# A change to a kernel

A Trainium2 kernel in raw Bass. Each change is traced through the code before it is run; then its result is given, and at the end why.

## The inputs

From the reference program:

~~~python
D_MODEL = 1024
BATCH = 1
SEQ = 512
DEPTH = 2
GRID_W = 64
CTX_LEN = 256
N_MIXERS = 3
N_MOD = 9
D_FF = 2816
EPS = 1e-6
N_FOURIER_GROUPS = 4
D_CONV = D_MODEL
CONV_K = 31
N_HEADS = 16
HEAD_DIM = D_MODEL // N_HEADS
WIN_R = 8
WIN_C = 16
Q_BLOCK_C = 16
K_BAND_C = 32
N_COL_BLOCKS = GRID_W // Q_BLOCK_C
NEG_INF = -1e30
N_LAYERS_A = len(range(0, DEPTH, N_MIXERS))
N_LAYERS_B = len(range(1, DEPTH, N_MIXERS))
N_LAYERS_C = len(range(2, DEPTH, N_MIXERS))
kernel_name = "hybrid_fnet_conformer_natten_prefix_dit"
_drawn_inputs = setup_inputs
def setup_inputs(seed: int = 0) -> dict:
    key = jax.random.key(seed)
    ks = jax.random.split(key, 24)
    D = D_MODEL
    def nrm(k, shape, s):
        return jax.random.normal(k, shape, jnp.float32) * s
    return {
        "x": nrm(ks[0], (BATCH, SEQ, D), 1.0),
        "c": nrm(ks[1], (BATCH, D), 1.0),
        "ctx": nrm(ks[2], (BATCH, CTX_LEN, D), 1.0),
        "c_ctx": nrm(ks[3], (D,), 1.0),
        "w_mod": nrm(ks[4], (DEPTH, D, N_MOD * D), 0.5 * D ** -0.5),
        "b_mod": nrm(ks[5], (DEPTH, N_MOD * D), 0.02),
        "w_ff_in": nrm(ks[6], (DEPTH, 2, D, 2 * D_FF), D ** -0.5),
        "w_ff_out": nrm(ks[7], (DEPTH, 2, D_FF, D), D_FF ** -0.5),
        "fnet_w_out": nrm(ks[8], (N_LAYERS_A, D, D), D ** -0.5),
        "fnet_b_out": nrm(ks[9], (N_LAYERS_A, D), 0.02),
        "conv_w_in": nrm(ks[10], (N_LAYERS_B, D, 2 * D_CONV), D ** -0.5),
        "conv_b_in": nrm(ks[11], (N_LAYERS_B, 2 * D_CONV), 0.02),
        "conv_w_dw": nrm(ks[12], (N_LAYERS_B, CONV_K, D_CONV), CONV_K ** -0.5),
        "conv_b_dw": nrm(ks[13], (N_LAYERS_B, D_CONV), 0.02),
        "conv_ln_g": 1.0 + nrm(ks[14], (N_LAYERS_B, D_CONV), 0.02),
        "conv_ln_b": nrm(ks[15], (N_LAYERS_B, D_CONV), 0.02),
        "conv_w_out": nrm(ks[16], (N_LAYERS_B, D_CONV, D), D_CONV ** -0.5),
        "conv_b_out": nrm(ks[17], (N_LAYERS_B, D), 0.02),
        "na_w_qkv": nrm(ks[18], (N_LAYERS_C, D, 3 * D), D ** -0.5),
        "na_q_gain": 1.0 + nrm(ks[19], (N_LAYERS_C, HEAD_DIM), 0.02),
        "na_k_gain": 1.0 + nrm(ks[20], (N_LAYERS_C, HEAD_DIM), 0.02),
        "na_rpb": nrm(ks[21], (N_LAYERS_C, N_HEADS, 2 * WIN_R - 1, 2 * WIN_C - 1), 0.1),
        "na_w_o": nrm(ks[22], (N_LAYERS_C, D, D), D ** -0.5),
    }
def setup_inputs(seed=0):
    import zlib
    import numpy as np
    out = dict(_drawn_inputs(seed))
    spreads = {}
    factors = {'fnet_b_out': 8.0,
     'conv_b_in': 8.0,
     'conv_b_dw': 8.0,
     'conv_ln_g': 8.0,
     'conv_ln_b': 8.0,
     'conv_b_out': 8.0}
    for name, (base, spread) in spreads.items():
        noise = np.random.default_rng([zlib.crc32(name.encode()), seed]).standard_normal(out[name].shape)
        drawn = base * np.exp(spread * noise) if base else spread * noise
        out[name] = __import__('jax').numpy.asarray(drawn.astype(out[name].dtype))
    for name, factor in factors.items():
        out[name] = (out[name] * factor).astype(out[name].dtype)
    return out
~~~

## The kernel

This version passes the check below. Parts that the changes do not touch are left out, as marked.

~~~python
from contextlib import ExitStack
import numpy as np
import concourse.bass as bass
from concourse import mybir
F32 = mybir.dt.float32
F32R = mybir.dt.float32r
ALU = mybir.AluOpType
ACT = mybir.ActivationFunctionType
P = 128
EPS = 1e-6
# ... lines 11 to 17 stand in the diff
    TC = T // P
    FF = w_ff_out.shape[2]
    NI = FF // (2 * P)
    TAPS = conv_w_dw.shape[1]
# ... lines 22 to 25 left out
    NMU = NV * D // MU
    GW = D // N_GROUPS
    assert T == 512 and D == 1024 and FF == NI * 2 * P and NI % 2 == 1 and GW == 2 * P
    HEAD = 4
    ROWS = 2 * NMU
# ... lines 31 to 42 left out
    def before(ch, taps, less=0):
        return sum(len(t) - less for t in taps[:ch])
    TERMS = 4
    FFA, FNET, FFB, FFC, CONV, FFD = range(6)
    FF_PHASE = [FFA, FFB, FFC, FFD]
    seen = [0, 0, 0]
    def place(b, n=1):
        seen[b] += n
        return b, seen[b] - n
    UP, DOWN, DOWN_LAST, FIRST = {}, {}, {}, {}
    WO_UNITS = {}
    x_, y_, z_ = 0, 1, 2
    FIRST[FFA] = [place(x_), place(y_)]
    for ph, f in ((FFA, 0), (FNET, None), (FFB, 1), (FFC, 2), (CONV, None), (FFD, 3)):
        nxt = ph + 1
        if f is not None:
            place(x_, NI - 1), place(y_, NI - 1)
            UP[f] = FIRST[ph]
            DOWN[f] = place(z_, NI - 1)
            DOWN_LAST[f] = place(x_)
            x_, y_, z_ = y_, z_, x_
# ... lines 64 to 79 stand in the diff
                               (FFC, CONV, KD * (NI + 1)), (CONV, FFD, len(PROJ))):
        HB[nxt] = HB[prev] + updates
    HN = [1, 2, 3, 4, 6]
    NORM_MOD = [4, 4, 6, 6, 7]
    NORM_FF = {1: 0, 3: 1, 4: 2}
    NORM_PROJ = {2: FNET, 6: CONV}
    HALF_ADDS = KD - 2
    HT = T // 2
    HALF = [slice(0, HT), slice(HT, T)]
    def last_round_h(f):
        return HB[FF_PHASE[f]] + KD * (NI - 1)
    def h_ready(n, hf, o):
        if n in NORM_FF:
            return last_round_h(NORM_FF[n]) + KD * hf + o + 1
        first = HB[NORM_PROJ[n]]
        return first + o + 1 if o < KD - 2 else first + KD - 2 + 2 * hf + (o - KD + 2) + 1
# ... lines 96 to 101 stand in the diff
    IN_ORDER = list(range(KD))
    OUT_ORDER = [(2 * hf + t, half) for hf in range(2) for half in range(2) for t in range(2)]
    OUT_BY_ACT = [0, 1, 2, 3, 5, 7]
    ctx = ExitStack()
    with ctx:
        def sb(name, shape, dt=F32):
            return ctx.enter_context(nc.sbuf_tensor(name, shape, dt))
        def sem(name):
            return ctx.enter_context(nc.semaphore(name))
        h = sb("h", [P, KD, T])
        a_hi = sb("a_hi", [P, KD, T], F32R)
        a_lo = sb("a_lo", [P, KD, T], F32R)
        p_hi = sb("p_hi", [P, 2, 2, T], F32R)
        p_lo = sb("p_lo", [P, 2, 2, T], F32R)
        w_hi = [sb(f"w_hi{b}", [P, 16, P], F32R) for b in range(3)]
        w_lo = [sb(f"w_lo{b}", [P, 16, P], F32R) for b in range(3)]
        raw_pair = [sb(f"raw_pair{s}", [P, 16, 2, P]) for s in range(2)]
        raw_down = sb("raw_down", [P, 16, P])
# ... lines 120 to 123 left out
        tmp_a = sb("tmp_a", [P, 2, T])
        tmp_b = sb("tmp_b", [P, 2, T])
        tmp_c = sb("tmp_c", [P, 2, T])
        sq_sum = sb("sq_sum", [P, T])
# ... lines 128 to 150 left out
        y_hi = p_hi[:].rearrange("p a b n -> p (a b) n")
        y_lo = p_lo[:].rearrange("p a b n -> p (a b) n")
# ... lines 153 to 163 left out
        C_COL, B_IN, B_DW, LN_G, LN_B, B_OUT, B_FNET = 0, 8, 24, 32, 40, 48, 56
        ps = [ctx.enter_context(nc.psum_tensor(f"bank{b}", [P, 512], F32)) for b in range(8)]
        TOK_BANK, RSTD_BANK, MEAN_BANK, MOD_BANK, Y_SUM_BANK = 4, 5, 6, 7, 7
        HEAD_BANK = {2: 2, 3: 3}
        HALF_BANK = {1: (3, 5), 2: (4, 5), 3: (3, 5), 4: (3, 5), 6: (4, 5)}
        def tok_bank(n, hf):
            return ps[HALF_BANK[n][hf]][:, 0:2]
        def half_tmp(k):
# ... lines 172 to 178 stand in the diff
        s_head_in = [sem(f"head_half_loaded{n}") for n in range(2 * HEAD)]
        s_pair_in = [sem(f"pair_loaded{s}") for s in range(2)]
        s_down_in = sem("down_loaded")
# ... lines 182 to 191 left out
        s_w = [sem(f"w_ready{b}") for b in range(3)]
# ... lines 193 to 200 left out
        s_mod = sem("mod_ready")
# ... lines 202 to 225 left out
        s_half_rb = [sem(f"half_rstd_broadcast{hf}") for hf in range(2)]
        s_half_t = [sem(f"half_normed_ready{hf}") for hf in range(2)]
        s_half_hi = [sem(f"half_a_hi_ready{hf}") for hf in range(2)]
        s_rstd_copy = sem("rstd_copied")
        s_half_a = [sem(f"half_a_ready{hf}") for hf in range(2)]
        s_spec = sem("spectrum_ready")
# ... lines 232 to 237 stand in the diff
        s_cgu = sem("conv_in_ready")
        s_sig = sem("sigmoid_ready")
        s_u = sem("conv_u_ready")
# ... lines 241 to 263 left out
        def _(sp):
            def load_pair(pair, cols0, cols1):
                dst = raw_pair[pair % 2][:].rearrange("p (s k) j n -> p s k (j n)", s=2)
                sp.dma_start(dst[:, 0], cols0).then_inc(s_pair_in[pair % 2], 16)
                sp.dma_start(dst[:, 1], cols1).then_inc(s_pair_in[pair % 2], 16)
# ... lines 269 to 286 left out
            def mod_loads(unit, layer, col):
                for half, src in enumerate(mod_unit(layer, col)):
                    sp.wait_ge(s_mod_mac, unit * 8 - 24 + 4 * (half + 1))
                    sp.dma_start(raw_mod[:, half], src).then_inc(s_mod_in[half], 16)
            for t in range(TC):
                sp.dma_start(x_rows[:, t], x[0, t * P:(t + 1) * P, :]).then_inc(s_x_in, 16)
            def head_load(unit):
                for half, src in enumerate(mod_unit(0, unit * MU)):
                    sp.dma_start(head_rows[unit][:, 4 * half:4 * half + 4], src).then_inc(
# ... lines 296 to 298 left out
            sp.wait_ge(s_h, KD)
            head_load(3)
            sp.wait_ge(s_mod_mac, KD)
            head_load(1)
            sp.wait_ge(s_head_sum, 1)
            ff_pair(0, 0, 0)
            sp.wait_ge(s_head_sum, 2)
            for half, src in enumerate(mod_unit(0, HEAD * MU)):
                sp.dma_start(raw_mod[:, half], src).then_inc(s_mod_in[half], 16)
            sp.wait_ge(s_mod_mac, 2 * KD)
            ff_pair(0, 1, 1)
            def converted(unit):
                sp.wait_ge(s_w[unit[0]], unit[1] + 1)
            def ff_step(f, i, unit, layer, col, load_up):
                if load_up is not None:
                    sp.wait_ge(s_w[UP[f][1][0]], i + (UP[f][1][1] + 1))
                    load_up()
                if not isinstance(i, int) or i > 0:
                    sp.wait_ge(s_w[DOWN[f][0]], i + DOWN[f][1])
# ... lines 318 to 324 stand in the diff
            def feed_forward(f, next_pairs):
                first = PAIR[FF_PHASE[f]]
                u0 = FF_UNIT0[f]
                if u0 is not None:
                    layer, j0 = layer_unit(u0 + 1)
                    ff_step(f, 0, u0 + 1, layer, j0 * MU, lambda: ff_pair(f, 2, first + 2))
# ... lines 331 to 333 left out
                else:
                    ff_step(f, 0, None, 0, 0, lambda: ff_pair(f, 2, first + 2))
# ... lines 336 to 341 left out
                with sp.Fori(0, LOOP_STEPS[f]) as r:
                    for odd in range(2):
                        step(r * 2 + (1 + odd), odd, f < 3)
                for i in range(1 + 2 * LOOP_STEPS[f], NI - 2):
                    step(i, (i - 1) % 2, i < UNIT_STEPS[f])
                for n, i in enumerate((NI - 2, NI - 1)):
# ... lines 348 to 350 left out
                        la, j = layer_unit(unit)
                        ff_step(f, i, unit, la, j * MU, load_up)
# ... lines 353 to 360 stand in the diff
            for q in range(2):
                converted(WO_UNITS[FNET][2 * q])
                converted(WO_UNITS[FNET][2 * q + 1])
                ff_pair(1, q, PAIR[FFB] + q)
            feed_forward(1, [lambda: ff_pair(2, 0, PAIR[FFC]), lambda: ff_pair(2, 1, PAIR[FFC] + 1)])
            feed_forward(2, [lambda: conv_pair(0, PAIR[CONV]), lambda: conv_pair(1, PAIR[CONV] + 1)])
            def conv_converted(ch):
                converted(CONV_UNITS[ch])
# ... lines 369 to 381 left out
            for n, (t, half) in enumerate(OUT_ORDER):
                sp.wait_ge(s_out_row, n + 1)
                sp.dma_start(out[0, t * P:(t + 1) * P, half * 512:(half + 1) * 512],
                             out_rows[0][:, t, half * 512:(half + 1) * 512]).then_inc(s_out, 16)
            sp.wait_ge(s_out, 16 * 2 * TC)
        @block.gpsimd
        def _(pool):
            pool.memset(ident[:], 0.0).then_inc(s_const, 1)
            pool.memset(ones[:], 1.0).then_inc(s_const, 1)
            pool.memset(mean_w[:], 1.0 / D).then_inc(s_const, 1)
# ... lines 392 to 439 left out
        def _(act):
            def pair_hi(unit, pair, j):
                b = unit[0]
                act.wait_ge(s_pair_in[pair % 2], 32 * (pair // 2 + 1))
                act.activation(w_hi[b][:], raw_pair[pair % 2][:, :, j, :], ACT.Copy).then_inc(s_w_hi[b], 1)
            def down_hi(b, loads):
                act.wait_ge(s_down_in, loads)
                act.activation(w_hi[b][:], raw_down[:], ACT.Copy).then_inc(s_w_hi[b], 1)
# ... lines 448 to 482 left out
            def half_square(n, hf, o):
# ... lines 484 to 488 left out
                act.activation(tmp_a[:, o % 2, hs], h[:, d, hs], ACT.Square).then_inc(s_half_sq[hf], 1)
            def half_std(n, hf):
                act.wait_ge(s_half_tok[hf], HN.index(n) + 1)
                act.activation(tok_std[:, 2 * hf:2 * hf + 2], tok_bank(n, hf), ACT.Sqrt, bias=eps_col[:],
                               scale=1.0 / D).then_inc(s_half_std[hf], 1)
# ... lines 494 to 498 left out
            def ff_norm(n, layer, v, next_hi_unit, among=None):
                f = NORM_FF[n]
                act.activation(table_dummy[:], eps_col[:], ACT.Sqrt)
                act.wait_ge(s_take, last_round_h(f))
                next_hi_unit()
                for o in range(KD):
                    half_square(n, 0, o)
                for o in range(3):
                    half_square(n, 1, o)
                half_std(n, 0)
                half_square(n, 1, 3)
                for k in range(4):
                    half_hi(n, 0, k, layer, v)
                    half_square(n, 1, 4 + k)
                if among is None:
                    for k in range(4, KD):
                        half_hi(n, 0, k, layer, v)
                    half_std(n, 1)
# ... lines 517 to 531 stand in the diff
            def project_norm(n, layer, v, next_hi_unit):
                act.activation(table_dummy[:], eps_col[:], ACT.Sqrt)
                for o in range(KD - 2):
# ... lines 535 to 553 left out
            def silu(f, i, ch):
                act.wait_ge(s_gu, i * 2 + (2 * NI * f + ch + 1))
                act.activation(tmp_a[:, ch], ps[2 * ch][:], ACT.Silu).then_inc(s_silu, 1)
            def product_hi(f, i, ch, par):
                act.wait_ge(s_prod, i * 2 + (2 * NI * f + ch + 1))
                act.activation(p_hi[:, par, ch], tmp_b[:, ch], ACT.Copy).then_inc(s_p_hi, 1)
            def next_hi(f, i, ch, par):
                pair = PAIR[FF_PHASE[f]] + par + 1
                act.wait_ge(s_pair_in[pair % 2], (i - par) * 16 + 32 * (pair // 2 + 1))
                b = UP[f][ch][0]
                act.activation(w_hi[b][:], raw_pair[pair % 2][:, :, ch, :], ACT.Copy).then_inc(s_w_hi[b], 1)
# ... lines 565 to 615 left out
            pair_hi(FIRST[FFA][0], 0, 0)
            act.wait_ge(s_mod, 2)
            modulated(0, ACT.Identity, mod[:, 0, KD:2 * KD], mod[:, 0, 0:KD],
                      [(4, lambda: pair_hi(FIRST[FFA][1], 0, 1))])
            feed_forward(0, (FIRST[FNET][0], PAIR[FNET]))
            def spectrum_hi(g):
                for t in range(TC):
# ... lines 623 to 639 stand in the diff
            pair_hi(WO_UNITS[FNET][3], PAIR[FNET] + 2, 1)
            act.wait_ge(s_take, HB[FNET] + 4)
            pair_hi(FIRST[FFB][0], PAIR[FFB], 0)
            project_norm(2, 0, 6, lambda: pair_hi(FIRST[FFB][1], PAIR[FFB], 1))
            feed_forward(1, (FIRST[FFC][0], PAIR[FFC]))
            ff_norm(3, 1, 0, lambda: pair_hi(FIRST[FFC][1], PAIR[FFC], 1))
            feed_forward(2, (FIRST[CONV][0], PAIR[CONV]))
            ff_norm(4, 1, 3, lambda: pair_hi(FIRST[CONV][1], PAIR[CONV], 1))
# ... lines 648 to 702 left out
        def _(dve):
            def pair_lo(unit, pair, j):
                b, use = unit
                dve.wait_ge(s_w_hi[b], use + 1)
                dve.tensor_tensor(w_lo[b][:], raw_pair[pair % 2][:, :, j, :], w_hi[b][:].bitcast(F32),
                                  ALU.subtract).then_inc(s_w[b], 1)
            def down_lo(unit):
                b, use = unit
                dve.wait_ge(s_w_hi[b], use + 1)
                dve.tensor_tensor(w_lo[b][:], raw_down[:], w_hi[b][:].bitcast(F32),
                                  ALU.subtract).then_inc(s_w[b], 1)
# ... lines 714 to 775 left out
            def normed(n, src, after=()):
                q = n // 5
                def lo(k):
                    dve.wait_ge(s_a_full, KD * q + k + 1)
                    dve.tensor_tensor(a_lo[:, k], tmp_c[:, k % 2], a_hi[:, k].bitcast(F32),
                                      ALU.subtract).then_inc(s_a, 1)
# ... lines 782 to 785 left out
                for k in range(KD):
                    if k >= 2:
                        dve.wait_ge(s_a_full, KD * q + k - 1)
                    dve.tensor_tensor(tmp_b[:, k % 2], src[:, k], ps[RSTD_BANK][:], ALU.mult).then_inc(s_t, 1)
# ... lines 790 to 792 left out
            def half_rstd(n, hf):
                r = HN.index(n)
                cols = slice(2 * hf, 2 * hf + 2)
# ... lines 796 to 800 left out
                                      ALU.mult).then_inc(s_half_diag[hf], 1)
            def half_normed(n, hf, k, layer, v):
                hs, r = HALF[hf], HN.index(n)
# ... lines 804 to 812 stand in the diff
                                         scalar=mod[:, layer, (v + 1) * KD + k:(v + 1) * KD + k + 1],
                                         in1=sq_sum[:, hs] if copied else rstd_bank(n, hf), op0=ALU.mult, op1=ALU.mult).then_inc(s_half_t[hf], 1)
            def half_lo(n, hf, k, layer, v):
                hs = HALF[hf]
                dve.wait_ge(s_half_hi[hf], KD * HN.index(n) + k + 1)
                dve.scalar_tensor_tensor(out=a_lo[:, k, hs], in0=half_tmp(k)[:, hs],
                                         scalar=mod[:, layer, v * KD + k:v * KD + k + 1],
                                         in1=a_hi[:, k, hs].bitcast(F32), op0=ALU.add,
                                         op1=ALU.subtract).then_inc(s_half_a[hf], 1)
            def half_chunks(n, hf, ks, layer, v):
# ... lines 823 to 827 left out
            def ff_norm(n, layer, v, call, next_lo_unit, among=None):
                f = NORM_FF[n]
                for d in range(4):
                    flush_half(f, 0, d)
                next_lo_unit()
                for d in range(4, KD):
                    flush_half(f, 0, d)
                mod_columns(call)
                for d in range(3):
                    flush_half(f, 1, d)
                half_rstd(n, 0)
                flush_half(f, 1, 3)
                for k in range(4):
                    half_normed(n, 0, k, layer, v)
                    flush_half(f, 1, 4 + k)
                    if k > 0:
                        half_lo(n, 0, k - 1, layer, v)
                if among is None:
                    half_normed(n, 0, 4, layer, v)
                    half_lo(n, 0, 3, layer, v)
                    for k in range(5, KD):
                        half_normed(n, 0, k, layer, v)
                        half_lo(n, 0, k - 1, layer, v)
                    half_lo(n, 0, KD - 1, layer, v)
                    half_rstd(n, 1)
                    half_chunks(n, 1, range(KD), layer, v)
                    return
# ... lines 855 to 863 stand in the diff
                gate_product(f, i, ch)
                product_lo(f, i, ch, par)
            def gate_product(f, i, ch):
                dve.wait_ge(s_silu, i * 2 + (2 * NI * f + ch + 1))
                dve.tensor_tensor(tmp_b[:, ch], tmp_a[:, ch], ps[2 * ch + 1][:], ALU.mult).then_inc(s_prod, 1)
            def product_lo(f, i, ch, par):
                dve.wait_ge(s_p_hi, i * 2 + (2 * NI * f + ch + 1))
                dve.tensor_tensor(p_lo[:, par, ch], tmp_b[:, ch], p_hi[:, par, ch].bitcast(F32),
                                  ALU.subtract).then_inc(s_p, 1)
            def flush(f, done, d):
                dve.wait_ge(s_take, done * KD + (HB[FF_PHASE[f]] + d + 1))
                dve.scalar_tensor_tensor(out=h[:, d], in0=ps[4 + d % 4][:], scalar=half_gate[:, f, d:d + 1],
                                         in1=h[:, d], op0=ALU.mult, op1=ALU.add).then_inc(s_h, 1)
            def flush_half(f, hf, d):
                hs = HALF[hf]
                dve.wait_ge(s_take, last_round_h(f) + KD * hf + d + 1)
                dve.scalar_tensor_tensor(out=h[:, d, hs], in0=ps[4 + d % 4][:, hs], scalar=half_gate[:, f, d:d + 1],
                                         in1=h[:, d, hs], op0=ALU.mult, op1=ALU.add).then_inc(s_h, 1)
            def next_lo(f, i, ch, par):
                b, use = UP[f][ch]
# ... lines 884 to 943 left out
            def project(n, layer, v, after, first_lo_unit):
                ph = NORM_PROJ[n]
# ... lines 946 to 973 left out
            def add_mixer_bias(layer, col):
                dve.wait_ge(s_mod, (4, 7)[layer])
                dve.tensor_tensor(mix_bias[:, layer], mod[:, layer, 5 * KD:6 * KD], vecs[:, col:col + KD],
                                  ALU.mult).then_inc(s_bias, 1)
                dve.wait_ge(s_bias, (KD + 1) * layer + 1)
                for d in range(KD):
                    dve.tensor_scalar(h[:, d], h[:, d], mix_bias[:, layer, d:d + 1], None,
                                      ALU.add).then_inc(s_bias, 1)
                dve.wait_ge(s_bias, (KD + 1) * (layer + 1))
# ... lines 983 to 992 left out
            def head_row(unit):
# ... lines 994 to 998 left out
                dve.scalar_tensor_tensor(out=mod_rows[:], in0=ps[HEAD_BANK[unit]][0:ROWS, :],
                                         scalar=ident[0:ROWS, HEAD_ROW + unit:HEAD_ROW + unit + 1],
                                         in1=mod_rows[:], op0=ALU.mult, op1=ALU.add).then_inc(s_head_row, 1)
# ... lines 1002 to 1018 left out
            for v in range(NV):
                dve.tensor_scalar(bmv[:, :, v], bm[:, :, v], 1.0 if v % 3 == 1 else 0.0, None,
                                  ALU.add).then_inc(s_vec, 1)
# ... lines 1022 to 1024 left out
            pair_lo(FIRST[FFA][0], 0, 0)
            mod_columns(0)
            normed(0, h, [(4, lambda: pair_lo(FIRST[FFA][1], 0, 1))])
            feed_forward(0, (FIRST[FNET][0], PAIR[FNET]))
# ... lines 1029 to 1050 stand in the diff
            feed_forward(1, (FIRST[FFC][0], PAIR[FFC]))
            ff_norm(3, 1, 0, 4, lambda: pair_lo(FIRST[FFC][1], PAIR[FFC], 1))
            feed_forward(2, (FIRST[CONV][0], PAIR[CONV]))
            ff_norm(4, 1, 3, 5, lambda: pair_lo(FIRST[CONV][1], PAIR[CONV], 1))
            add_mixer_bias(1, B_OUT)
            for ch in range(KD + 1):
                if ch < KD:
# ... lines 1058 to 1060 left out
                    dve.scalar_tensor_tensor(out=u_pad[:, ch % 3, HALO:HALO + T], in0=ps[2 * (ch % 2)][:],
                                             scalar=vecs[:, B_IN + ch:B_IN + ch + 1], in1=tmp_a[:, ch % 2],
                                             op0=ALU.add, op1=ALU.mult).then_inc(s_u, 1)
# ... lines 1064 to 1129 left out
        def _(pe):
            def product(bank, wh, wl, xh, xl, start, stop):
                pe.matmul(bank, wh, xh, start=start, stop=False, skip_group_check=True)
                pe.matmul(bank, wl, xh, start=False, stop=False, skip_group_check=True)
                return pe.matmul(bank, wh, xl, start=False, stop=stop, skip_group_check=True)
# ... lines 1135 to 1140 left out
            def mod_transpose(call):
                pe.wait_ge(s_mod_row, MOD_CALLS[call][1])
                bank = ps[MOD_T_BANK[call]]
                for j in range(UC):
                    ins = pe.transpose(bank[:, j * ROWS:(j + 1) * ROWS], mod_rows[:, j * P:(j + 1) * P],
                                       ident[0:ROWS, 0:ROWS])
                ins.then_inc(s_mod_t, 1)
            def head_sum(unit):
                for half in range(2):
                    pe.wait_ge(s_head_in[2 * unit + half], 16)
                    for k in range(4 * half, 4 * half + 4):
                        ins = pe.matmul(ps[HEAD_BANK[unit]][0:ROWS, :], silu_c[:, k:k + 1].to_broadcast([P, ROWS]),
                                        head_rows[unit][:, k], start=k == 0, stop=k == KD - 1)
                ins.then_inc(s_head_sum, 1)
            def token_sums(n):
                pe.wait_ge(s_sq_sum, ADDS * (n // 5 + 1))
                for t in range(TC):
                    ins = pe.matmul(ps[TOK_BANK][:, t:t + 1], sq_sum[:, t * P:(t + 1) * P], ones[:, 0:1],
                                    start=True, stop=True, skip_group_check=True)
                ins.then_inc(s_tok, 1)
            def spread_rstd(n):
                for t in range(TC):
                    pe.wait_ge(s_diag, TC * (n // 5) + t + 1)
                    ins = pe.matmul(ps[RSTD_BANK][:, t * P:(t + 1) * P], ones[:], diag[:, t], start=True,
                                    stop=True, skip_group_check=True)
                ins.then_inc(s_rb, 1)
            def half_sums(n, hf):
# ... lines 1168 to 1170 left out
                for t in range(2):
                    tok = slice((2 * hf + t) * P, (2 * hf + t + 1) * P)
                    pe.matmul(bank[:, t:t + 1], sq_sum[:, tok], ones[:, 0:1], start=True, stop=False,
                              skip_group_check=True)
                    ins = pe.matmul(bank[:, t:t + 1], tmp_a[:, (KD - 1) % 2, tok], ones[:, 0:1], start=False,
                                    stop=True, skip_group_check=True)
                ins.then_inc(s_half_tok[hf], 1)
            def half_spread(n, hf):
                r, bank = HN.index(n), rstd_bank(n, hf)
                for t in range(2):
                    pe.wait_ge(s_half_diag[hf], 2 * r + t + 1)
                    ins = pe.matmul(bank[:, t * P:(t + 1) * P], ones[:], diag[:, 2 * hf + t], start=True, stop=True,
                                    skip_group_check=True)
                ins.then_inc(s_half_rb[hf], 1)
            def in_half(b, banks, n, hf, waits_a):
                hs, r = HALF[hf], HN.index(n)
                for k in range(KD):
# ... lines 1188 to 1197 left out
                    for s in range(2):
                        ins = pe.matmul(ps[banks + s][:, hs], w_hi[b][:, s * KD + k], a_lo[:, k, hs], start=False,
# ... lines 1200 to 1205 left out
            def first_two(units, n, done):
                for hf in range(2):
                    for ch, (b, use) in enumerate(units):
                        if hf == 0:
                            pe.wait_ge(s_w[b], use + 1)
                        ins = in_half(b, 2 * ch, n, hf, ch == 0)
                        if hf == 1:
                            ins.then_inc(done, 1)
            def in_chunk(b, banks, waits_a, done):
                for k in range(KD):
# ... lines 1216 to 1225 left out
                    for s in range(2):
                        ins = pe.matmul(ps[banks + s][:], w_hi[b][:, s * KD + k], a_lo[:, k], start=False,
                                        stop=k == KD - 1, skip_group_check=True)
                ins.then_inc(done, 1)
            def up(f, i, ch, waits_a):
                b, use = UP[f][ch]
# ... lines 1232 to 1235 left out
            def down(f, done, par, unit):
# ... lines 1237 to 1239 left out
                for d in range(KD):
# ... lines 1241 to 1246 left out
                    for j in range(2):
                        ins = product(ps[4 + d % 4][:], w_hi[b][:, j * KD + d], w_lo[b][:, j * KD + d],
                                      p_hi[:, par, j], p_lo[:, par, j], j == 0, j == 1)
                    ins.then_inc(s_take, 1)
            def feed_forward(f, n):
# ... lines 1252 to 1283 left out
                b, use = DOWN_LAST[f]
                pe.wait_ge(s_w[b], use + 1)
                pe.wait_ge(s_p, 2 * NI * (f + 1))
            def last_down(f, hf, ds):
                hs, b = HALF[hf], DOWN_LAST[f][0]
                for d in ds:
                    pe.wait_ge(s_h, last_round_h(f) + KD * hf + d - 3)
                    for j in range(2):
                        ins = product(ps[4 + d % 4][:, hs], w_hi[b][:, j * KD + d], w_lo[b][:, j * KD + d],
# ... lines 1293 to 1303 left out
            def project(uses, order_waits, n):
                first = HB[NORM_PROJ[n]]
                for e, (o, hf) in enumerate(PROJ):
                    b, use = uses[o // 2]
# ... lines 1308 to 1312 left out
                    for k in range(KD):
                        if o == 0:
                            pe.wait_ge(*order_waits(k))
                        ins = product(ps[o % 4][:, hs], w_hi[b][:, dd * KD + k], w_lo[b][:, dd * KD + k],
# ... lines 1317 to 1326 left out
            pe.wait_ge(s_x_in, 16 * TC)
            for d in range(KD):
                if d >= 4:
                    pe.wait_ge(s_h, d - 3)
                for t in range(TC):
                    ins = pe.transpose(ps[d % 4][:, t * P:(t + 1) * P], x_rows[:, t, d * P:(d + 1) * P], ident[:])
                ins.then_inc(s_take, 1)
# ... lines 1334 to 1343 left out
            for k in range(KD):
                ins = pe.transpose(ps[6][:, 256 + 32 * k:256 + 32 * k + TAPS], wdw_rows[:, k],
                                   ident[0:TAPS, 0:TAPS])
            ins.then_inc(s_vec_t, 1)
# ... lines 1348 to 1350 left out
            mod_sum(1)
            pe.wait_ge(s_head_row, 2)
# ... lines 1353 to 1361 stand in the diff
                        pe.wait_ge(s_y, TC * (g - 1) + t + 1)
                    if g == 0 and t == 2:
                        half_sums(1, 1)
                        half_spread(1, 1)
                    for k in range(2):
                        kk = 2 * g + k
# ... lines 1368 to 1393 stand in the diff
                if g + 1 < N_GROUPS:
                    channel_dft(g + 1)
                sequence_dft(g)
            project(WO_UNITS[FNET], lambda k: (s_f, k + 1), 2)
# ... lines 1398 to 1401 left out
            def conv_taps(ch):
# ... lines 1403 to 1406 left out
                for j, tap in enumerate(PE_TAPS[ch]):
                    pe.wait_ge(s_diag_tap, before(ch, PE_TAPS) + j + 1)
                    ins = pe.matmul(ps[4 + ch % 2][:], tap_matrix(ch, j), u_pad[:, ch % 3, tap:tap + T],
                                    start=j == 0, stop=j == n - 1, skip_group_check=True)
                ins.then_inc(s_pe_tap, 1)
            for ch in range(KD):
                b, use = CONV_UNITS[ch]
                if ch == 0:
                    first_two(CONV_UNITS[0:2], 4, s_cgu)
                elif ch >= 2:
                    pe.wait_ge(s_w[b], use + 1)
# ... lines 1418 to 1423 left out
            pe.matmul(ps[MEAN_BANK][:], mean_w[:], sq_sum[:], start=True, stop=True).then_inc(s_mean, 1)
# ... lines 1425 to 1428 left out
            def out_transpose(n):
# ... lines 1430 to 1433 left out
                for j in range(4):
                    ins = pe.transpose(ps[n % 4][:, j * P:(j + 1) * P], h[:, 4 * half + j, t * P:(t + 1) * P], ident[:])
                ins.then_inc(s_out_t, 1)
            last_down(3, 0, range(KD))
            last_down(3, 1, range(4))
            for n in range(4):
                out_transpose(n)
# ... lines 1441 to 1461 stand in the diff
    import concourse.bacc as _bacc
    from concourse.bass_utils import run_bass_kernel_spmd as _run
    nc = _bacc.Bacc("TRN2", target_bir_lowering=False, num_devices=1)
    arrays, args = {}, []
# ... lines 1466 to 1477 stand in the diff
    return r.results[0]["out_h"]
~~~

## The check

Each version is built for the chip and then run in the instruction-level simulator with its race detector on. The run must end, and the outputs must be finite and agree with the reference within bounds. A version can fail by a data race, a semaphore race, a deadlock, NaN or inf, wrong values, a read of memory that it has not written, or a refusal by the build. The simulator fills memory that was never written with NaN and refuses most reads of bytes that still belong to an earlier tile.

## Change 1, to the kernel above

~~~diff
--- before.py
+++ after.py
@@ -11,7 +11,7 @@
 N_GROUPS = 4
 def hybrid_backbone(nc, x, c, w_mod, b_mod, w_ff_in, w_ff_out, fnet_w_out, fnet_b_out, conv_w_in,
                     conv_b_in, conv_w_dw, conv_b_dw, conv_ln_g, conv_ln_b, conv_w_out, conv_b_out,
-                    dft_pair, dft_tail, out):
+                    dft_pair, out):
     T = x.shape[1]
     D = x.shape[2]
     KD = D // P
@@ -64,16 +64,14 @@
             if ph != FFD:
                 FIRST[nxt] = [place(x_), place(y_)]
         elif ph == FNET:
-            TABLE_TAIL = place(z_)
-            WO_UNITS[ph] = [place(x_), place(y_), place(z_), place(x_)]
-            x_, y_, z_ = y_, z_, x_
+            WO_UNITS[ph] = [place(z_), place(x_), place(y_), place(z_)]
             FIRST[nxt] = [place(x_), place(y_)]
         else:
             CONV_UNITS = FIRST[ph] + [place((x_, y_, z_)[ch % 3]) for ch in range(2, KD)]
             WO_UNITS[ph] = [place(z_), place(x_), place(y_), place(z_)]
             FIRST[nxt] = [place(x_), place(y_)]
     PAIR = {FFA: 0, FNET: NI, FFB: NI + 3, FFC: 2 * NI + 3, CONV: 3 * NI + 3, FFD: 3 * NI + 9}
-    TAIL = {FFA: 0, FNET: NI, FFB: NI + 1, FFC: 2 * NI + 1, FFD: 3 * NI + 1}
+    TAIL = {FFA: 0, FFB: NI, FFC: 2 * NI, FFD: 3 * NI}
     HB = {"x": 0, FFA: KD}
     PROJ = [(o, None) for o in range(KD - 2)] + [(o, hf) for hf in range(2) for o in (KD - 2, KD - 1)]
     for prev, nxt, updates in ((FFA, FNET, KD * (NI + 1)), (FNET, FFB, len(PROJ)), (FFB, FFC, KD * (NI + 1)),
@@ -96,6 +94,9 @@
     MOD_CALLS = [(0, 2, 0), (2, 4, HEAD), (4, NI + 3, HEAD + 2), (NI + 3, NI + 5, NI + 5),
                  (NI + 5, 2 * NI + 4, NI + 7), (2 * NI + 4, 2 * NMU - 2, 2 * NI + 6)]
     MOD_T_BANK = [0, 6, 0, 6, 0, 0]
+    HC = GW // 2 + 1
+    NK = T // 2 + 2
+    SEQ = [(0, 1), (1, 1), (0, 0), (1, 0)]
     GATE_MOD = [3, 5, 6, 7]
     ADDS = KD - 1
     WO_ORDER = [4 * q + j + 2 * dd for q in range(2) for j in range(2) for dd in range(2)]
@@ -172,7 +173,17 @@
             return (tmp_b if k % 4 < 2 else tmp_c)[:, k % 2]
         def rstd_bank(n, hf):
             return ps[HALF_BANK[n][hf]][:, HT:T]
-        SEQ_BANKS = [(4, 6)] * (N_GROUPS - 1) + [(1, 2)]
+        q_rows = tmp_a
+        f_rows = tmp_b
+        FT = HC * 2
+        table_tile = [w[b][:].rearrange("p a n -> p (a n)") for w in (w_hi, w_lo) for b in (FIRST[FNET][0][0],
+                                                                                       FIRST[FNET][1][0])]
+        def channel_table(part, kk):
+            return table_tile[2 * part][:, kk * FT:(kk + 1) * FT]
+        def sequence_table(part, t, s):
+            tile = table_tile[2 * part + (1 if t < TC - 1 else 0)]
+            first = t * 2 * NK if t < TC - 1 else 2 * FT
+            return tile[:, first + s * NK:first + (s + 1) * NK]
         s_c_in = sem("c_loaded")
         s_vec_in = sem("vec_loaded")
         s_x_in = sem("x_loaded")
@@ -232,6 +243,8 @@
         s_y_hi = sem("y_hi_ready")
         s_y = sem("y_ready")
         s_seq = sem("sequence_dft_ready")
+        s_q = sem("sine_part_copied")
+        s_fold = sem("f_folded")
         s_f_hi = sem("f_hi_ready")
         s_f = sem("f_ready")
         s_bias = sem("mixer_bias_added")
@@ -318,7 +331,7 @@
                 elif f == 3:
                     sp.wait_ge(s_pool_tap, before(KD, POOL_TAPS, 1))
                 elif f > 0:
-                    converted((None, TABLE_TAIL, DOWN_LAST[1])[f])
+                    converted(DOWN_LAST[f - 1])
                 ff_down(f, i)
                 if unit is not None:
                     mod_loads(unit, layer, col)
@@ -353,8 +366,6 @@
                     else:
                         ff_step(f, i, None, 0, 0, load_up)
             feed_forward(0, [lambda: fourier_pair(PAIR[FNET]), lambda: wo_pair(fnet_w_out, 0, PAIR[FNET] + 1)])
-            converted(DOWN_LAST[0])
-            sp.dma_start(raw_down[:].rearrange("p a n -> p (a n)"), dft_tail).then_inc(s_down_in, 16)
             converted(FIRST[FNET][0])
             converted(FIRST[FNET][1])
             wo_pair(fnet_w_out, 1, PAIR[FNET] + 2)
@@ -517,15 +528,17 @@
                     for k in range(KD):
                         half_hi(n, 1, k, layer, v)
                     return
-                act.wait_ge(s_half_rb[0], 1)
-                act.activation(sq_sum[:, HALF[0]], rstd_bank(n, 0), ACT.Copy).then_inc(s_rstd_copy, 1)
                 half_std(n, 1)
+                for hf in range(2):
+                    act.wait_ge(s_half_rb[hf], 1)
+                    act.activation(sq_sum[:, HALF[hf]], rstd_bank(n, hf), ACT.Copy).then_inc(s_rstd_copy, 1)
                 for k in range(4):
                     half_hi(n, 1, k, layer, v)
+                among(0)
                 for hf in range(2):
                     for k in (4, 5):
                         half_hi(n, hf, k, layer, v)
-                among()
+                among(1)
                 for hf in range(2):
                     for k in (6, 7):
                         half_hi(n, hf, k, layer, v)
@@ -623,17 +636,21 @@
                     act.wait_ge(s_spec, TC * g + t + 1)
                     if g > 0:
                         act.wait_ge(s_seq, TC * (g - 1) + t + 1)
-                    act.activation(y_hi[:, t], ps[t][:], ACT.Copy).then_inc(s_y_hi, 1)
-            ff_norm(1, 0, 3, lambda: pair_hi(FIRST[FNET][1], PAIR[FNET], 1), lambda: spectrum_hi(0))
-            down_hi(TABLE_TAIL[0], 16 * (TAIL[FNET] + 1))
+                    act.activation(y_hi[:, t, 0:FT], ps[t][:, 0:FT], ACT.Copy).then_inc(s_y_hi, 1)
+            ff_norm(1, 0, 3, lambda: pair_hi(FIRST[FNET][1], PAIR[FNET], 1), spectrum_hi)
             for g in range(N_GROUPS):
-                if g + 1 < N_GROUPS:
-                    spectrum_hi(g + 1)
+                act.wait_ge(s_seq, TC * (g + 1))
                 for cc in range(2):
-                    act.wait_ge(s_seq, TC * (g + 1))
-                    act.activation(a_hi[:, 2 * g + cc], ps[SEQ_BANKS[g][cc]][:], ACT.Copy).then_inc(s_f_hi, 1)
-                if g == N_GROUPS - 2:
+                    if g > 0:
+                        act.wait_ge(s_fold, 2 * g - 1 + cc)
+                    act.activation(q_rows[:, cc, 0:NK], ps[4 + cc][:, 0:NK], ACT.Copy).then_inc(s_q, 1)
+                for cc in range(2):
+                    act.wait_ge(s_fold, 2 * g + cc + 1)
+                    act.activation(a_hi[:, 2 * g + cc], f_rows[:, cc], ACT.Copy).then_inc(s_f_hi, 1)
+                if g == 0:
                     pair_hi(WO_UNITS[FNET][0], PAIR[FNET] + 1, 0)
+                if g + 2 < N_GROUPS:
+                    spectrum_hi(g + 2)
             pair_hi(WO_UNITS[FNET][1], PAIR[FNET] + 1, 1)
             pair_hi(WO_UNITS[FNET][2], PAIR[FNET] + 2, 0)
             act.wait_ge(s_take, HB[FNET] + 2)
@@ -804,9 +821,9 @@
                 if k == 0:
                     dve.wait_ge(s_half_rb[hf], r + 1)
                     dve.wait_ge(s_mod, NORM_MOD[r])
-                copied = n == 1 and hf == 0 and k >= 4
+                copied = n == 1 and k >= 4
                 if copied:
-                    dve.wait_ge(s_rstd_copy, 1)
+                    dve.wait_ge(s_rstd_copy, hf + 1)
                 if k >= 4:
                     dve.wait_ge(s_half_a[hf], KD * r + k - 3)
                 dve.scalar_tensor_tensor(out=half_tmp(k)[:, hs], in0=h[:, k, hs],
@@ -855,9 +872,10 @@
                 half_lo(n, 0, 3, layer, v)
                 half_rstd(n, 1)
                 half_chunks(n, 1, range(4), layer, v)
+                among(0)
                 half_chunks(n, 0, range(4, 6), layer, v)
                 half_chunks(n, 1, range(4, 6), layer, v)
-                among()
+                among(1)
                 half_chunks(n, 0, range(6, 8), layer, v)
                 half_chunks(n, 1, range(6, 8), layer, v)
             def gated(f, i, ch, par):
@@ -1029,22 +1047,32 @@
             def spectrum_lo(g):
                 for t in range(TC):
                     dve.wait_ge(s_y_hi, TC * g + t + 1)
-                    dve.tensor_tensor(y_lo[:, t], ps[t][:], y_hi[:, t].bitcast(F32), ALU.subtract).then_inc(s_y, 1)
-            ff_norm(1, 0, 3, 2, lambda: pair_lo(FIRST[FNET][1], PAIR[FNET], 1), lambda: spectrum_lo(0))
-            down_lo(TABLE_TAIL)
-            add_mixer_bias(0, B_FNET)
+                    dve.tensor_tensor(y_lo[:, t, 0:FT], ps[t][:, 0:FT], y_hi[:, t, 0:FT].bitcast(F32),
+                                      ALU.subtract).then_inc(s_y, 1)
+            ff_norm(1, 0, 3, 2, lambda: pair_lo(FIRST[FNET][1], PAIR[FNET], 1), spectrum_lo)
             for g in range(N_GROUPS):
-                if g + 1 < N_GROUPS:
-                    spectrum_lo(g + 1)
+                for cc in range(2):
+                    q = 2 * g + cc
+                    dve.wait_ge(s_q, q + 1)
+                    if g > 0:
+                        dve.wait_ge(s_f, q - 1)
+                    ahead, back = (ALU.subtract, ALU.add) if cc == 0 else (ALU.add, ALU.subtract)
+                    cos, sin = ps[6 + cc], q_rows[:, cc]
+                    dve.tensor_tensor(f_rows[:, cc, 0:T // 2 + 1], cos[:, 0:T // 2 + 1], sin[:, 0:T // 2 + 1], ahead)
+                    dve.tensor_tensor(f_rows[:, cc, T - 1:T // 2:-1], cos[:, 1:T // 2], sin[:, 1:T // 2],
+                                      back).then_inc(s_fold, 1)
                 for cc in range(2):
                     dve.wait_ge(s_f_hi, 2 * g + cc + 1)
-                    dve.tensor_tensor(a_lo[:, 2 * g + cc], ps[SEQ_BANKS[g][cc]][:], a_hi[:, 2 * g + cc].bitcast(F32),
+                    dve.tensor_tensor(a_lo[:, 2 * g + cc], f_rows[:, cc], a_hi[:, 2 * g + cc].bitcast(F32),
                                       ALU.subtract).then_inc(s_f, 1)
-                if g == N_GROUPS - 2:
+                if g == 0:
                     pair_lo(WO_UNITS[FNET][0], PAIR[FNET] + 1, 0)
-                if g == N_GROUPS - 1:
-                    pair_lo(WO_UNITS[FNET][1], PAIR[FNET] + 1, 1)
-                    pair_lo(WO_UNITS[FNET][2], PAIR[FNET] + 2, 0)
+                if g + 2 < N_GROUPS:
+                    spectrum_lo(g + 2)
+                if g == 1:
+                    add_mixer_bias(0, B_FNET)
+            pair_lo(WO_UNITS[FNET][1], PAIR[FNET] + 1, 1)
+            pair_lo(WO_UNITS[FNET][2], PAIR[FNET] + 2, 0)
             project(2, 0, 6, [(2, lambda: pair_lo(WO_UNITS[FNET][3], PAIR[FNET] + 2, 1)),
                               (5, lambda: pair_lo(FIRST[FFB][0], PAIR[FFB], 0))],
                     lambda: pair_lo(FIRST[FFB][1], PAIR[FFB], 1))
@@ -1353,9 +1381,7 @@
             mod_transpose(0)
             feed_forward(0, 0)
             last_round(0, 1)
-            b_chan, b_seq = FIRST[FNET][0][0], (FIRST[FNET][1][0], TABLE_TAIL[0])
-            pe.wait_ge(s_w[b_chan], FIRST[FNET][0][1] + 1)
-            th = [w[b_chan][:].rearrange("p (z k a) n -> p z k (a n)", z=2, k=2)[:, 0] for w in (w_hi, w_lo)]
+            pe.wait_ge(s_w[FIRST[FNET][0][0]], FIRST[FNET][0][1] + 1)
             def channel_dft(g):
                 for t in range(TC):
                     if g > 0:
@@ -1368,26 +1394,20 @@
                         if t % 2 == 0:
                             pe.wait_ge(s_half_a[t // 2], kk + 1)
                         tok = slice(t * P, (t + 1) * P)
-                        ins = product(ps[t][:], a_hi[:, kk, tok], a_lo[:, kk, tok], th[0][:, k], th[1][:, k],
-                                      k == 0, k == 1)
+                        ins = product(ps[t][:, 0:FT], a_hi[:, kk, tok], a_lo[:, kk, tok], channel_table(0, k),
+                                      channel_table(1, k), k == 0, k == 1)
                     ins.then_inc(s_spec, 1)
             def sequence_dft(g):
-                if g == N_GROUPS - 1:
-                    pe.wait_ge(s_y, TC * g + SEQ_BANKS[g][1] + 1)
-                elif g > 0:
-                    pe.wait_ge(s_f, 2 * g)
+                if g == 0:
+                    pe.wait_ge(s_w[FIRST[FNET][1][0]], FIRST[FNET][1][1] + 1)
+                else:
+                    pe.wait_ge(s_fold, 2 * g)
                 for t in range(TC):
-                    if g == 0 and t % 2 == 0:
-                        b, use = (FIRST[FNET][1], TABLE_TAIL)[t // 2]
-                        pe.wait_ge(s_w[b], use + 1)
                     pe.wait_ge(s_y, TC * g + t + 1)
-                    tabs = [w[b_seq[t // 2]][:].rearrange("p (t s a) n -> p t s (a n)", t=2, s=2)[:, t % 2]
-                            for w in (w_hi, w_lo)]
-                    for cc in range(2):
-                        for s in range(2):
-                            ch = slice(s * GW + cc * P, s * GW + (cc + 1) * P)
-                            ins = product(ps[SEQ_BANKS[g][cc]][:], y_hi[:, t, ch], y_lo[:, t, ch], tabs[0][:, s],
-                                          tabs[1][:, s], t == 0 and s == 0, t == TC - 1 and s == 1)
+                    for m, (cc, s) in enumerate(SEQ):
+                        ch = slice(s * HC + cc, s * HC + cc + P)
+                        ins = product(ps[4 + m][:, 0:NK], y_hi[:, t, ch], y_lo[:, t, ch], sequence_table(0, t, s),
+                                      sequence_table(1, t, s), t == 0, t == TC - 1)
                     ins.then_inc(s_seq, 1)
             channel_dft(0)
             for g in range(N_GROUPS):
@@ -1441,21 +1461,26 @@
             last_down(3, 1, range(4, KD))
             for n in range(4, 8):
                 out_transpose(n)
-def dft_tables(T, D):
+def dft_table(T, D):
     gw = D // N_GROUPS
-    kc = np.arange(gw)
-    ang = 2 * np.pi * ((kc[:, None] * kc[None, :]) % gw) / gw
+    hc, nk = gw // 2 + 1, T // 2 + 2
+    ang = 2 * np.pi * ((np.arange(gw)[:, None] * np.arange(hc)[None, :]) % gw) / gw
     chan = np.concatenate([np.cos(ang), np.sin(ang)], axis=1) / np.sqrt(gw)
-    ks = np.arange(T)
-    ang = 2 * np.pi * ((ks[:, None] * ks[None, :]) % T) / T
-    seq = np.concatenate([np.cos(ang), -np.sin(ang)], axis=1) / np.sqrt(T)
-    unit0 = np.zeros((P, 16, P))
-    unit0[:, :8] = chan.reshape(2, P, 4, P).transpose(1, 0, 2, 3).reshape(P, 8, P)
-    rows = seq.reshape(T // P, P, 2 * T).transpose(1, 0, 2)
-    unit1 = rows[:, :2].reshape(P, 16, P)
-    pair = np.stack([unit0, unit1], axis=2).reshape(P, -1)
-    tail = rows[:, 2:].reshape(P, -1)
-    return pair.astype(np.float32), tail.astype(np.float32)
+    ang = 2 * np.pi * ((np.arange(T)[:, None] * np.arange(nk)[None, :]) % T) / T
+    seq = np.concatenate([np.cos(ang), np.sin(ang)], axis=1) / np.sqrt(T)
+    unit = np.zeros((2, P, 16 * P))
+    rows = seq.reshape(T // P, P, 2 * nk)
+    unit[0, :, :2 * hc] = chan[:P]
+    unit[0, :, 2 * hc:4 * hc] = chan[P:]
+    unit[0, :, 4 * hc:4 * hc + 2 * nk] = rows[3]
+    for t in range(3):
+        unit[1, :, t * 2 * nk:(t + 1) * 2 * nk] = rows[t]
+    pair = unit.reshape(2, P, 16, P).transpose(1, 2, 0, 3).reshape(P, -1)
+    return pair.astype(np.float32)
+def spectrum_order(D):
+    order = np.arange(D).reshape(-1, P)
+    order[1::2] = order[1::2, ::-1]
+    return order.reshape(-1)
 _INS = ["x", "c", "w_mod", "b_mod", "w_ff_in", "w_ff_out", "fnet_w_out", "fnet_b_out", "conv_w_in", "conv_b_in",
         "conv_w_dw", "conv_b_dw", "conv_ln_g", "conv_ln_b", "conv_w_out", "conv_b_out"]
 def kernel(**inputs):
@@ -1466,12 +1491,13 @@
     def give(name, a):
         arrays[name] = a
         args.append(nc.dram_tensor(name, a.shape, mybir.dt.from_np(a.dtype), kind="ExternalInput").ap())
+    shape = inputs["x"].shape
     for name in _INS:
-        give(f"in_{name}", np.ascontiguousarray(inputs[name]))
-    shape = inputs["x"].shape
-    pair, tail = dft_tables(shape[1], shape[2])
-    give("dft_pair", pair)
-    give("dft_tail", tail)
+        a = inputs[name]
+        if name == "fnet_w_out":
+            a = np.asarray(a)[:, spectrum_order(shape[2]), :]
+        give(f"in_{name}", np.ascontiguousarray(a))
+    give("dft_pair", dft_table(shape[1], shape[2]))
     args.append(nc.dram_tensor("out_h", shape, F32, kind="ExternalOutput").ap())
     hybrid_backbone(nc, *args)
     r = _run(nc, [arrays], core_ids=[0])
~~~

### Trace

1. The diff in order.
 - Signature: `dft_tail` goes.
 - Units: `TABLE_TAIL` goes, `WO_UNITS[FNET]` becomes z,x,y,z, `TAIL` is recounted.
 - Constants: HC=129, NK=258, `SEQ`.
 - Views: `q_rows`=tmp_a, `f_rows`=tmp_b, FT=258, table slices.
 - Semaphores `s_q`, `s_fold`.
 - SP: `converted(DOWN_LAST[f - 1])`, tail load removed.
 - ACT `ff_norm`: both rstd halves copied to `sq_sum`, `among(0)`/`among(1)`.
 - ACT loop: q copies, f conversion.
 - DVE: `copied` for both halves, fold with reversed write.
 - PE: 258-column products, banks 4 to 7.
 - Host: new table, reordered `fnet_w_out`.

2. Weight slots. After FFA, x,y,z = 1,2,0, so `FIRST[FNET]` is slots 1 and 2, and `WO_UNITS[FNET]` slots 0,1,2,0. Does a conversion overwrite a live table? WO[0] goes into slot 0, last used by `DOWN_LAST[0]`; ACT converts it after `s_seq` 4, behind last_down on PE. WO[1] and WO[2] overwrite the tables after ACT's g=3 wait `s_seq` 16. WO[3] replaces WO[0] after `s_take` HB+2, when o=0,1 are finished. FIRST[FFB][0] replaces WO[1] after HB+4. Each reuse is covered; DVE's lo half inherits this through `s_w_hi`.

3. Raw tail. FFA performs NI down loads; with one load removed, FFB starts at NI, FFC at 2NI, FFD at 3NI, as `TAIL` now says. `converted(DOWN_LAST[0])` guards raw_down for f=1 and `DOWN_LAST[1]` for f=2. The counts agree.

4. Table layout. A unit has 2048 columns. Unit 0 holds 2·258 channel columns, then 516 for row block 3: 1032. Unit 1 holds 3·516=1548. `table_tile` is [hi b0, hi b1, lo b0, lo b1], so `2 * part` is b0 and `+1` is b1. For t=3, `first` = 2·258 = 516, the host's 4·hc. The host transpose yields P,16,2,128, the raw pair layout. No table column is unwritten.

5. Values. cc=0 reads spectrum columns k=0..127; cc=1 reads 1..128, standing for channel 255−p, where the sine changes sign. Ahead is cos−sin for cc=0 and cos+sin for cc=1. `T - 1:T // 2:-1` covers 511..257, 255 elements, matching 1..255. `order[1::2]` reverses odd chunks of 128, so position p meets weight row 255−p. The numbers agree. Highest y column read is 129+1+127=257, inside FT.

6. Operands. Each fold has one PSUM input (`ps[6 + cc]`) and one SBUF input (`q_rows`), legal by the Trainium skill's PSUM page. The reversed write is a step of −1 in SBUF. The first fold has no increment; does the second's cover it? VectorE's queue is strict FIFO by that page, both folds run on it, and `s_fold` comes from the later. Matmul outputs of 258 fp32 fit a bank.

7. Handshake by hand. g=0: seq(0) raises `s_seq` to 4; ACT copies banks 4 and 5, `s_q` 1,2; DVE folds, `s_fold` 1,2; ACT writes a_hi 0,1; DVE a_lo, `s_f` 1,2; then spectrum 2. PE meanwhile ran channel_dft(2) on `s_y` 5..8 and halves k=4,5, then seq(1) on `s_fold` 2. g=1: q copies wait `s_fold` 1,2; folds wait `s_f` 1,2; seq(2) waits 4. g=3: seq(3) waits 6, `s_y` 13..16. Does anything wait on itself? spectrum_hi(3) waits `s_spec` 13..16 and `s_seq` 9..12; PE needs `s_fold` 4 and `s_y` up to 12, already given. No cycle.

8. Buffer reuse. tmp_a is last read for n=1 by `half_sums(1, 1)`, ahead of the copy's `s_half_rb[1]`. tmp_b chunks 4,5 are drained through `s_half_hi`. a_hi[2g+cc] is overwritten after seq(g), which PE issues after channel_dft(g). y_hi[:, t] waits `s_seq`. sq_sum halves are overwritten after their token sums: `s_half_rb[hf]` follows `half_sums` on PE.

9. Rstd banks. `HALF_BANK[1]` is (3, 5). Bank 3: ACT's copy follows `half_hi(n, 0, 3)` in its stream, which needs the normed chunk k=3, so DVE's direct bank 3 reads are over. PE's t=3 write to bank 3 follows `s_half_a[1]` 2, later than the copies. Bank 3 closes.

10. Bank 5. ACT now runs `half_std(n, 1)`, the hf=0 copy, then `act.wait_ge(s_half_rb[hf], 1)` with hf=1 and a copy of `rstd_bank(n, 1)`, bank 5 columns 256..511. DVE runs `half_rstd(n, 1)` and `half_chunks(n, 1, range(4), ...)`; `half_normed(1, 1, 0)` waits `s_half_rb[hf]` to r+1 = 1 and, with k<4, not `copied`, reads `rstd_bank(n, hf)`: the same columns. Does anything separate them? `s_mod` concerns mod columns; `s_rstd_copy` is awaited only for k≥4; ACT's `half_hi(n, 1, 0)` comes after its copy. Both engines are released by one increment, on all four quadrants of bank 5. The removed order put the only copy after hf=0 chunk 3, and hf=1 had none.

11. Severity. The two accesses are reads, so no byte is at stake by memory order. The Trainium skill's PSUM page nevertheless says ScalarE-read with VectorE-read on one bank × quadrant raises `PSUM_COLLISION` and that colliding readers mostly get wrong data. Streams of 256 elements starting together overlap.

12. Remaining places. seq(0) writes bank 5 after `s_y` of spectrum 0, later than DVE's k<4 reads and ACT's copy. `add_mixer_bias(0)` at g=1 changes h after all normed reads. Project writes banks 0 to 3 after `s_f` 1, which follows spectrum 3. These close.

13. Forecast. Arithmetic, slots, counts and deadlock order all close. What remains is step 10, a bank met by two engines with no order between them on every schedule. A check that counts read against read on a bank should report it as a bank conflict; one that asks for a write would let the version through.

Verdict before the run: it fails with a data race (chance of passing: 50 in 100).

### Result

The version failed with a data race.

~~~text
PsumBankConflict: PSUM bank conflict (core 0): DVE READ(bank5) and the earlier Activation READ(bank5) both use PSUM bank 5, partitions 0-31, and nothing orders them: the earlier instruction is Activation instruction #155 and engine DVE is only synchronized with Activation instructions through #153.
Prior Instruction I-1328 : ACT Activation wait:S[half_rstd_broadcast1]>=1 out=[dt.float32@sq_sum_set+256:[[512, 128], [1, 256]]] in=[dt.float32@bank5_set+256:[[512, 128], [1, 256]], 0, 1, 0] func=ActivationFunctionType.Copy  update:S[rstd_copied]++1
Current Instruction I-3220 : DVE TensorScalarPtr wait:S[mod_ready]>=4 out=[dt.float32@tmp_b_set+256:[[1024, 128], [1, 256]]] in=[dt.float32@h_set+256:[[4096, 128], [1, 256]], dt.float32@mod_set+32:[[144, 128], [1, 1]], dt.float32@bank5_set+256:[[512, 128], [1, 256]]] op0=AluOpType.mult reverse0=False op1=AluOpType.mult reverse1=False apply_transpose=False is_tensor_scalar_addr=False is_scalar_tensor_tensor=True is_tensor_tensor_scan=False negate_second_output=False  update:S[half_normed_ready1]++1
~~~

## Trying a fix

Step 10 found it: Activation #155, copying bank 5 under half_rstd_broadcast1, and DVE I-3220, half_normed(1, 1, 0), are unordered. Extending `copied` to every hf=1 chunk makes DVE await `rstd_copied` 2 and read `sq_sum`, removing its bank 5 reads; ACT's copy order stays.

~~~diff
--- before.py
+++ after.py
@@ -822,5 +822,5 @@
                     dve.wait_ge(s_half_rb[hf], r + 1)
                     dve.wait_ge(s_mod, NORM_MOD[r])
-                copied = n == 1 and k >= 4
+                copied = n == 1 and (k >= 4 or hf == 1)
                 if copied:
                     dve.wait_ge(s_rstd_copy, hf + 1)
~~~

Chunks 0 to 3 of half 1 now wait for both ACT copies and read only SBUF. Those copies need `half_rstd(1, 1)` and PE's spread, both independent of these chunks, so no cycle appears. Half 0 keeps its direct bank 3 reads, ordered before the copy by `half_hi(n, 0, 3)`. The remaining risk is a later fault in the fold or the spectrum that the first report hid; the traced orders there appear to close. Chance of passing: 85 in 100.

The patched version passed the check.

The pass confirms that with DVE's half 1 reads moved to `sq_sum` the bank conflict is gone and no later fault shows in the check; the patched version was not run on a chip. The patch cures the fault and gives up the overlap of DVE's chunks 0 to 3 with the second copy. Bank 3's order by `half_hi(n, 0, 3)` rests on left-out lines. Moving the half 1 copy behind `half_hi(n, 1, 3)` was not tried.

## Why change 1 failed

The deciding rule, from the message and the Trainium skill's PSUM page, is that two engines may not use one bank and quadrant with nothing ordering them, reads included. Before the change ACT made no copy of half 1, so DVE alone read that half's rstd from bank 5. The page measured such overlapping reads raising `PSUM_COLLISION`, so a chip would be harmed if they overlap. This kernel on a chip: not run.

The trace in hindsight. The forecast of a failure was right, at even odds. Step 10 decided it, and its remark that the removed order had no copy of half 1 matches the diff.

The result settles step 13's doubt: the checker does count read against read.

One detail of step 12 is false: `s_f` 1 does not follow spectrum 3, since DVE gives it at g=0, before `spectrum_lo(2)` and `spectrum_lo(3)`. Banks 0 to 3 still close, because PE issues `project` after `sequence_dft(3)`, which waits `s_y` up to 16.

Step 9's closure of bank 3 rests partly on left-out lines, namely the waits inside `half_hi`. The passing check reported no conflict there in the patched version.

To carry over. When a change adds or moves an engine's access to a PSUM bank, list every other engine's access to the same bank and quadrant, reads included, and look for a chain of waits that orders the two. Two accesses released by the same semaphore increment have no order from it.
